# A change to a kernel

A Trainium2 kernel in raw Bass. Each change is traced through the code before it is run; then its result is given, and at the end why.

## The inputs

From the reference program:

~~~python
D_MODEL = 1024
BATCH = 1
SEQ = 256
DEPTH = 2
N_MIXERS = 2
N_A_LAYERS = (DEPTH + N_MIXERS - 1) // N_MIXERS
N_B_LAYERS = DEPTH // N_MIXERS
HG_HEADS = 8
HG_DK = D_MODEL // HG_HEADS
HG_DV = D_MODEL // HG_HEADS
HG_CHUNK = 128
LRU_WIDTH = D_MODEL
LRU_BLOCKS = 4
LRU_BW = LRU_WIDTH // LRU_BLOCKS
CONV_W = 4
CONV_LEFT = 2
LRU_C = 8.0
PEER_HEADS = 8
PEER_NKEYS = 128
PEER_NEXPERTS = PEER_NKEYS * PEER_NKEYS
PEER_DQ = 256
PEER_TOPK = 16
PEER_BLOCK = 128
EPS = 1e-6
DEEPNORM_ALPHA = (2 * DEPTH) ** 0.25
DEEPNORM_BETA = (8 * DEPTH) ** -0.25
LN_EPS = 1e-5
RMS_EPS = 1e-6
NUM_BUCKETS = 32
REL_MAX_DIST = 2048
REL_HEADS = 4
GDN_HEADS = 6
GDN_DK = 128
GDN_DV = 128
GDN_CONV = 4
GDN_CHUNK = 64
GDN_QK = GDN_HEADS * GDN_DK
GDN_V = GDN_HEADS * GDN_DV
SWA_CONFIGS = ((128, 1), (512, 4), (2048, 16))
SWA_GROUPS = len(SWA_CONFIGS)
SWA_HEADS = 4
SWA_HEAD_DIM = 64
SWA_BLOCK = 128
SWA_QKV = SWA_GROUPS * SWA_HEADS * SWA_HEAD_DIM
SWA_OUT = SWA_HEADS * SWA_HEAD_DIM
def setup_inputs(seed=0):
    out = dict(first_inputs(seed))
    for name, value in second_inputs(seed + 1).items():
        if name != "x":
            out[name + "_2"] = value
    return out
def setup_inputs(seed=0):
    import zlib
    import numpy as np
    out = dict(_drawn_inputs(seed))
    spreads = {}
    factors = {'norm_g': 2.822,
     'hg_norm_g': 7.714,
     'lru_b_a': 8.0,
     'lru_b_x': 8.0,
     'rel_bias_2': 5.798,
     'gdn_norm_w_2': 5.396,
     'diff_lambda_2': 8.0,
     'diff_norm_w_2': 7.075,
     'gla_b_gate_2': 7.167,
     'gla_norm_w_2': 7.266,
     'ffn_conv_b_2': 6.584}
    for name, (base, spread) in spreads.items():
        noise = np.random.default_rng([zlib.crc32(name.encode()), seed]).standard_normal(out[name].shape)
        drawn = base * np.exp(spread * noise) if base else spread * noise
        out[name] = jnp.asarray(drawn.astype(out[name].dtype))
    for name, factor in factors.items():
        out[name] = (out[name] * factor).astype(out[name].dtype)
    return out
~~~

## The kernel

This version passes the check below. Parts that the changes do not touch are left out, as marked.

~~~python
import math
from contextlib import ExitStack
import numpy as np
import concourse.bass as bass
from concourse import mybir
F32 = mybir.dt.float32
U32 = mybir.dt.uint32
ALU = mybir.AluOpType
ACT = mybir.ActivationFunctionType
AX = mybir.AxisListType
P = 128
T = 256
TT = T // P
D = 1024
DC = D // P
RING = 8
TILE = 1024
HG_HEADS = 8
LRU_BLOCKS = 4
PEER_HEADS = 8
# ... lines 21 to 38 left out
SKEW = 512
NEG = -1e30
PARAMS = [
# ... lines 42 to 48 left out
CONSTS = [
# ... lines 50 to 53 left out
def columns(table):
    at, out = 0, {}
    for name, n in table:
        out[name] = (at, n)
# ... lines 58 to 66 stand in the diff
]
STREAM_AT, STREAM_USED = columns(STREAM)
STREAM_TILES = -(-STREAM_USED // RING) * RING
# ... lines 70 to 72 left out
    def up(self, sem, by=1):
        self.count[id(sem)] = self.count.get(id(sem), 0) + by
        return self.count[id(sem)]
    def value(self, sem):
        return self.count.get(id(sem), 0)
def wide(ap, *shape):
# ... lines 79 to 85 stand in the diff
    ctx = ExitStack()
    with ctx:
        def sb(name, cols, dt=F32):
            return ctx.enter_context(nc.sbuf_tensor(name, [P, cols], dt))
        sems = {}
        def sem(name):
            if name not in sems:
                sems[name] = ctx.enter_context(nc.semaphore(name))
            return sems[name]
        X = sb("X", DC * T)
        H = sb("H", DC * T)
        ring = sb("ring", RING * TILE)
        BIG = sb("BIG", 128 * T)
        par = sb("par", n_params)
        con = sb("con", n_consts)
        mod = sb("mod", 2 * 6 * DC)
        coef = sb("coef", 112)
# ... lines 103 to 108 left out
        stat = sb("stat", 16)
        PA = ctx.enter_context(nc.psum_tensor("PA", [P, 4 * 512], F32))
        PB = ctx.enter_context(nc.psum_tensor("PB", [P, 4 * 512], F32))
        def p(name, i=0, n=None):
            at, size = pcol[name]
            return par[:, at + i:at + i + (size if n is None else n)]
        def c(name, i=0, n=None):
            at, size = ccol[name]
            return con[:, at + i:at + i + (size if n is None else n)]
        def big(at, n):
            return BIG[:, at:at + n]
        def chunks(ap, t=T):
            return ap.rearrange("p (c t) -> p c t", t=t)
        ident = c("ident")
# ... lines 123 to 128 stand in the diff
                    ("odd_in", 24), ("odd_out", DC), ("up1", 2 * FC)]
# ... lines 130 to 133 left out
        for d in range(2):
            HG.append(dict(chunks=DC, heads=HG_HEADS, v_made=d == 1,
                           q=big((0, 40 * T)[d], DC * T), v=big((24 * T, 8 * T)[d], DC * T),
                           logit=big((8 * T, 16 * T)[d], DC * T), k=big(48 * T, DC * T),
# ... lines 138 to 143 stand in the diff
                   gate=[big((16 + 8 * i) * T, 8 * T) for i in range(4)],
# ... lines 145 to 180 left out
        def _(sp):
            w = Tally()
            sp.dma_start(par[:, :], params_in).then_inc(sem("params_loaded"), 16)
            sp.dma_start(X[:, :], x_in).then_inc(sem("x_loaded"), 16)
            sp.dma_start(con[:, :], consts_in).then_inc(sem("consts_loaded"), 16)
            sp.dma_start(SM[:, :], small_in).then_inc(sem("small_loaded"), 16)
            def load(s, n):
# ... lines 188 to 194 stand in the diff
            sp.wait_ge(sem("result_ready"), w.up(sem("result_ready")))
            sp.dma_start(out, X[:, :]).then_inc(sem("result_stored"), 16)
            sp.wait_ge(sem("result_stored"), w.up(sem("result_stored"), 16))
        @block.tensor
        def _(pe):
            w = Tally()
            mm = nc.tensor.matmul
            def tile(n, it=0):
                pe.wait_ge(loaded[n % RING], (it + (n // RING + 1)) * 16)
                return ring[:, (n % RING) * TILE:(n % RING + 1) * TILE]
            def loop(n, body, peel=0):
                full = n // RING
                if full < 2 + (peel > 0):
                    for i in range(n):
                        body(i, 0)
                    return
                for i in range(RING * peel):
                    body(i, 0)
                with pe.Fori(peel, full) as it:
                    for i in range(RING):
                        body(i, it)
                for i in range(RING * full, n):
                    body(i, 0)
            def linear(name, src):
                r0, n = STREAM_AT[name]
                q0 = product_at[name][0]
                def body(i, it):
                    wt = tile(r0 + i, it)
                    if not isinstance(it, int) or q0 + i >= 4:
                        pe.wait_ge(taken, it * RING + (q0 + i - 3))
                    for k in range(DC):
                        ins = mm(product_slot(q0 + i), wt[:, k * P:(k + 1) * P],
                                 src[:, k * T:(k + 1) * T], start=k == 0, stop=k == DC - 1)
                    ins.then_inc(tile_done, 1)
                loop(n, body, peel=1 if q0 == 0 else 0)
# ... lines 230 to 244 stand in the diff
                return ins
# ... lines 246 to 248 left out
            def layer_norm():
                pe.wait_ge(sem("x_ready"), w.up(sem("x_ready")))
                column_sums(X[:, :], c("mean_d"), PA[:, 0:T]).then_inc(sem("mean_ready"), 1)
# ... lines 252 to 257 left out
            def decay_attention(cfg):
# ... lines 259 to 272 left out
                for lev in range(CROSS + 1):
                    dst = (PB, PA)[lev % 2]
# ... lines 275 to 301 left out
            def peer(layer):
# ... lines 303 to 305 left out
                r0, n = STREAM_AT[f"keys{layer}"]
# ... lines 307 to 341 left out
                r0, n = STREAM_AT[f"experts{layer}"]
                w0 = layer * NKEYS
                def up(r, i, it):
                    ut = tile(r0 + i, it)
                    for k in range(DC):
                        ins = mm(PB[:, (r % 4) * 512:(r % 4) * 512 + T], ut[:, k * P:(k + 1) * P],
                                 H[:, k * T:(k + 1) * T], start=k == 0, stop=k == DC - 1)
                    ins.then_inc(tile_done, 1)
# ... lines 350 to 367 left out
            def conv_ffn(i):
                linear(f"up{i}", X)
                r0, n = STREAM_AT[f"down{i}"]
                pe.wait_ge(sem("ffn_hidden_ready"), w.up(sem("ffn_hidden_ready")))
                for k in range(n):
                    wt = tile(r0 + k)
# ... lines 374 to 384 left out
            def even_mixer():
# ... lines 386 to 411 left out
                for h in range(GDN_HEADS):
                    if h >= 2:
                        pe.wait_ge(sem("decay_taken"), w.up(sem("decay_taken")))
                    dst = PB[:, (h % 2) * 512:(h % 2) * 512 + T]
# ... lines 416 to 425 left out
                for i, (a, b) in enumerate((("k", "k"), ("k", "q"))):
                    for j, (s, t) in enumerate(((0, 0), (0, 1), (1, 1))):
                        n = i * 3 + j
                        dst = (PA, PB)[n % 2]
# ... lines 430 to 544 left out
            def odd_mixer():
# ... lines 546 to 572 left out
                head_sums(4, e["sq"], c("mean_head"), PA).then_inc(sem("head_means"), 1)
                pe.wait_ge(sem("head_roots"), w.up(sem("head_roots")))
# ... lines 575 to 587 stand in the diff
            pe.wait_ge(sem("head_squares"), w.up(sem("head_squares")))
            head_sums(HG_HEADS, TMP, c("mean_head"), PA).then_inc(sem("head_means"), 1)
            pe.wait_ge(sem("head_roots"), w.up(sem("head_roots")))
# ... lines 591 to 602 stand in the diff
            all_taken("lru_in")
            r0, n = STREAM_AT["lru_gates"]
            for i in range(n):
                wt = tile(r0 + i)
                if i >= 2:
                    pe.wait_ge(sem("lru_gate_taken"), w.up(sem("lru_gate_taken")))
                for j in range(4):
                    m = (i % 2) * 4 + j
                    for k in range(2):
                        ins = mm(PA[:, (i % 2) * 1024 + j * T:(i % 2) * 1024 + (j + 1) * T],
                                 wt[:, (j * 2 + k) * P:(j * 2 + k + 1) * P],
                                 LRU["xc"][:, (2 * (m // 2) + k) * T:(2 * (m // 2) + k + 1) * T],
                                 start=k == 0, stop=k == 1)
                ins.then_inc(tile_done, 1)
            pe.wait_ge(sem("lru_gate_taken"), w.up(sem("lru_gate_taken")))
            pe.wait_ge(sem("lru_gate_taken"), w.up(sem("lru_gate_taken")))
# ... lines 619 to 638 stand in the diff
            conv_ffn(1)
            layer_norm()
        @block.scalar
        def _(act):
# ... lines 643 to 647 left out
            def evacuate(name, dst, func=ACT.Identity, first=0, last=None):
                q0, n = product_at[name]
                r0 = STREAM_AT[name][0]
                last = n if last is None else last
                if q0 + first > 0:
                    act.wait_ge(taken, q0 + first)
                def body(i, it):
                    act.wait_ge(tile_done, it * 8 + (r0 + i + 1))
                    fn(dst[:, bass.ds(it * (8 * T) + (i - first) * T, T)], product_slot(q0 + i),
                       func).then_inc(taken, 1)
# ... lines 658 to 668 left out
            def root(layer_norm=False):
                act.wait_ge(sem("mean_square_ready"), w.up(sem("mean_square_ready")))
                fn(inv[:, :], PA[:, 0:T], ACT.Sqrt,
                   bias=c("eps", 1 if layer_norm else 0, 1)).then_inc(sem("root_ready"), 1)
# ... lines 673 to 695 left out
            def peer(layer):
                evacuate(f"wq{layer}", big(0, 16 * T))
                r0, n = STREAM_AT[f"keys{layer}"]
# ... lines 699 to 718 left out
                r0, n = STREAM_AT[f"experts{layer}"]
# ... lines 720 to 823 left out
            def odd_mixer():
# ... lines 825 to 835 left out
                fn(e["g2"], e["g2"], ACT.Ln, bias=c("ones", 0, 1)).then_inc(sem("softplus_ln"), 1)
# ... lines 837 to 841 left out
                fn(stat[:, 8:10], stat[:, 6:8], ACT.Exp).then_inc(sem("lam_exp"), 1)
# ... lines 843 to 846 left out
                fn(e["sq"], PA[:, 0:4 * T], ACT.Sqrt, bias=c("eps", 0, 1)).then_inc(sem("head_roots"), 1)
            act.wait_ge(sem("params_loaded"), w.up(sem("params_loaded"), 16))
            act.wait_ge(sem("consts_loaded"), w.up(sem("consts_loaded"), 16))
            fn(coef[:, 0:DC], p("c", 0, DC), ACT.Silu).then_inc(sem("cond_ready"), 1)
            act.wait_ge(sem("lb_shifted"), w.up(sem("lb_shifted")))
            fn(coef[:, 40:48], coef[:, 40:48], ACT.Exp).then_inc(sem("lb_exp"), 1)
            act.wait_ge(sem("x_loaded"), w.up(sem("x_loaded"), 16))
            rms()
            evacuate("hg_in", big(0, 40 * T))
            all_taken("hg_in")
            fn(HG_G, HG_G, ACT.Silu).then_inc(sem("gate_silu"), 1)
            for d in range(2):
                cfg = HG[d]
                if d == 1:
                    act.wait_ge(sem("decay_out_taken"), w.up(sem("decay_out_taken")))
                logit = cfg["logit"] if d == 0 else chunks(cfg["logit"])[:, :, ::-1]
                fn(cfg["e"] if d == 0 else chunks(cfg["e"]), logit, ACT.Sigmoid)\
                    .then_inc(sem("gate_sigmoid"), 1)
                act.wait_ge(sem("gate_clamped"), w.up(sem("gate_clamped")))
                fn(cfg["e"], cfg["e"], ACT.Ln).then_inc(sem("log_gate"), 1)
# ... lines 867 to 875 stand in the diff
            fn(coef[:, 80:96], coef[:, 64:80], ACT.Abs).then_inc(sem("act_step"), 1)
            act.wait_ge(sem("act_step"), w.up(sem("act_step")))
            fn(coef[:, 80:96], coef[:, 80:96], ACT.Exp, scale=-1.0).then_inc(sem("act_step"), 1)
            act.wait_ge(sem("act_step"), w.up(sem("act_step")))
            fn(coef[:, 80:96], coef[:, 80:96], ACT.Ln, bias=c("ones", 0, 1)).then_inc(sem("softplus_ln"), 1)
            r0, n = STREAM_AT["lru_gates"]
            for i in range(n):
                d, kind, half = i // 4, (i // 2) % 2, i % 2
                act.wait_ge(tile_done, r0 + i + 1)
                for j in range(4):
                    m = half * 4 + j
                    ins = fn(LRU["gate"][d * 2 + kind][:, m * T:(m + 1) * T],
                             PA[:, half * 1024 + j * T:half * 1024 + (j + 1) * T], ACT.Sigmoid,
                             bias=p(("lru_b_a", "lru_b_x")[kind], d * DC + m, 1))
                ins.then_inc(sem("lru_gate_taken"), 1)
            for d in range(2):
                act.wait_ge(sem("log_a"), w.up(sem("log_a")))
                fn(LRU["a"], LRU["la"], ACT.Exp).then_inc(sem("lru_a"), 1)
                fn(LRU["m"], LRU["la"], ACT.Tanh, scale=-1.0).then_inc(sem("lru_tanh"), 1)
# ... lines 895 to 913 stand in the diff
            conv_ffn(1)
            act.wait_ge(sem("x_ready"), w.up(sem("x_ready")))
            layer_norm()
        @block.vector
        def _(dve):
            w = Tally()
            v = nc.vector
            tt, ts, stt = v.tensor_tensor, v.tensor_scalar, v.scalar_tensor_tensor
# ... lines 922 to 924 left out
            def loop(n, body):
                full = n // 8
                if full >= 2:
                    with dve.Fori(0, full) as it:
                        for i in range(8):
                            body(i, it)
                else:
                    full = 0
                for i in range(8 * full, n):
                    body(i, 0)
            def convolve(name, n, dst, weight, taps, shifts, bias):
                q0, r0 = product_at[name][0], STREAM_AT[name][0]
# ... lines 937 to 940 left out
                def body(i, it):
                    dve.wait_ge(tile_done, it * 8 + (r0 + i + 1))
                    ps = product_slot(q0 + i)
                    for q, tap in enumerate(order):
                        sh = taps[tap]
                        wc = weight(tap)[:, bass.ds(it * 8 + i, 1)]
                        out_ = dst[:, bass.ds(it * (8 * T) + (i * T + max(0, -sh)), T - abs(sh))]
                        src = ps[:, max(0, sh):T - max(0, -sh)]
                        if q:
                            dve.wait_ge(sem("conv_step"), it * (8 * per) + (s0 + i * per + q))
                            ins = stt(out_, src, wc, out_, ALU.mult, ALU.add)
                        elif bias is None:
                            ins = ts(out_, src, wc, None, ALU.mult)
                        else:
                            ins = ts(out_, src, wc, bias[:, bass.ds(it * 8 + i, 1)], ALU.mult, ALU.add)
                        ins.then_inc(sem("conv_step") if q < per else taken, 1)
                loop(n, body)
                w.up(sem("conv_step"), n * per)
            def add_product(name, gate=None):
                q0, n = product_at[name]
                r0 = STREAM_AT[name][0]
                dve.wait_ge(taken, q0)
                for m in range(n):
                    dve.wait_ge(tile_done, r0 + m + 1)
                    add_chunk(m, product_slot(q0 + m), gate).then_inc(taken, 1)
                dve.wait_ge(taken, q0 + n)
                v.tensor_copy(stat[:, 15:16], X[:, 0:1]).then_inc(sem("x_ready"), 1)
# ... lines 968 to 972 left out
            def add_sums(stream, gate=None):
                r0, n = STREAM_AT[stream]
                dve.wait_ge(tile_done, r0 + n)
                for m in range(DC):
                    ins = add_chunk(m, PA[:, m * T:(m + 1) * T], gate)
                ins.then_inc(sem("x_ready"), 1)
            def modulation(layer, sub, part):
                at = (layer * 6 + sub * 3 + part) * DC
                return mod[:, at:at + DC]
# ... lines 982 to 999 stand in the diff
                dve.wait_ge(sem("dve_step"), w.up(sem("dve_step")))
                tt(chunks(dst), chunks(X[:, :]), over(inv[:, :], DC), ALU.mult).then_inc(sem("dve_step"), 1)
                dve.wait_ge(sem("dve_step"), w.up(sem("dve_step")))
                for k in range(DC):
                    dk = dst[:, k * T:(k + 1) * T]
                    if shift is None:
                        ins = ts(dk, dk, gain[:, k:k + 1], None, ALU.mult)
# ... lines 1007 to 1009 left out
                    ins.then_inc(sem("dve_step"), 1)
                    dve.wait_ge(sem("dve_step"), w.up(sem("dve_step")))
# ... lines 1012 to 1019 left out
            def head_norm(o, sq, n, gain, gate):
                dve.wait_ge(sem("head_roots"), w.up(sem("head_roots")))
                v.reciprocal(sq, sq).then_inc(sem("dve_step"), 1)
                dve.wait_ge(sem("dve_step"), w.up(sem("dve_step")))
                tt(o, o, sq, ALU.mult).then_inc(sem("dve_step"), 1)
                dve.wait_ge(sem("dve_step"), w.up(sem("dve_step")))
# ... lines 1026 to 1038 left out
                ins.then_inc(sem("dve_step"), 1)
                dve.wait_ge(sem("dve_step"), w.up(sem("dve_step")))
            def decay_attention(cfg):
# ... lines 1042 to 1053 left out
                dve.wait_ge(sem("dve_step"), w.up(sem("dve_step")))
                diff(0)
                for lev in range(CROSS + 1):
# ... lines 1057 to 1065 left out
                    src = (PB, PA)[lev % 2]
# ... lines 1067 to 1078 left out
            def top16(scores, spare, n, width, val, idx):
                def row(a, i):
                    return a[:, i * width:(i + 1) * width]
                for half in range(2):
                    src = spare if half else scores
                    for i in range(n):
                        ins = v.max(val[:, i * 16 + half * 8:i * 16 + half * 8 + 8], row(src, i))
                    ins.then_inc(sem("dve_step"), 1)
                    dve.wait_ge(sem("dve_step"), w.up(sem("dve_step")))
# ... lines 1088 to 1092 left out
                    ins.then_inc(sem("dve_step"), 1)
                    dve.wait_ge(sem("dve_step"), w.up(sem("dve_step")))
# ... lines 1095 to 1100 left out
                    v.tensor_copy(IDX_F, idx).then_inc(sem("dve_step"), 1)
                    dve.wait_ge(sem("dve_step"), w.up(sem("dve_step")))
# ... lines 1103 to 1105 left out
                       wide(s[:, :, 1, :].unsqueeze(2), P, nh, TOPK, TOPK), ALU.add).then_inc(sem("dve_step"), 1)
                    dve.wait_ge(sem("dve_step"), w.up(sem("dve_step")))
                    top16(CAND, CAND_SPARE, nh, TOPK * TOPK, CVAL, cpos)
                    v.tensor_scalar(high, cpos, 4, None, ALU.logical_shift_right)
                    v.tensor_scalar(low, cpos, 15, None, ALU.bitwise_and).then_inc(sem("dve_step"), 1)
                    dve.wait_ge(sem("dve_step"), w.up(sem("dve_step")))
                    v.tensor_copy(HIGH_F, high)
                    v.tensor_copy(LOW_F, low).then_inc(sem("dve_step"), 1)
                    dve.wait_ge(sem("dve_step"), w.up(sem("dve_step")))
# ... lines 1115 to 1118 left out
                           ALU.is_equal).then_inc(sem("dve_step"), 1)
                        dve.wait_ge(sem("dve_step"), w.up(sem("dve_step")))
                        pick4 = PICK.rearrange("p (h k a) -> p h k a", k=TOPK, a=TOPK)
                        tt(pick4, pick4, wide(ids[:, :, side, :].unsqueeze(2), P, nh, TOPK, TOPK),
                           ALU.mult).then_inc(sem("dve_step"), 1)
                        dve.wait_ge(sem("dve_step"), w.up(sem("dve_step")))
                        v.tensor_reduce(chosen(t, side), pick, AX.X, ALU.add).then_inc(sem("dve_step"), 1)
                        dve.wait_ge(sem("dve_step"), w.up(sem("dve_step")))
# ... lines 1127 to 1130 left out
                    v.tensor_reduce(GSUM, gt, AX.X, ALU.add).then_inc(sem("dve_step"), 1)
                    dve.wait_ge(sem("dve_step"), w.up(sem("dve_step")))
                    v.reciprocal(GSUM, GSUM).then_inc(sem("dve_step"), 1)
                    dve.wait_ge(sem("dve_step"), w.up(sem("dve_step")))
# ... lines 1135 to 1186 left out
                            dve.wait_ge(sem("dve_step"), w.up(sem("dve_step")))
                            v.reduce_max(stat[:, 0:1], e["prob"], AX.X).then_inc(sem("dve_step"), 1)
                            dve.wait_ge(sem("dve_step"), w.up(sem("dve_step")))
# ... lines 1190 to 1192 left out
                            dve.wait_ge(sem("dve_step"), w.up(sem("dve_step")))
                            v.reduce_max(stat[:, 0:2], pr, AX.X).then_inc(sem("dve_step"), 1)
                            dve.wait_ge(sem("dve_step"), w.up(sem("dve_step")))
# ... lines 1196 to 1198 left out
                        v.reciprocal(stat[:, 2:2 + n], stat[:, 2:2 + n]).then_inc(sem("dve_step"), 1)
                        dve.wait_ge(sem("dve_step"), w.up(sem("dve_step")))
# ... lines 1201 to 1204 left out
                            tt(stat[:, 3:4], stat[:, 3:4], stat[:, 4:5], ALU.mult).then_inc(sem("dve_step"), 1)
                            dve.wait_ge(sem("dve_step"), w.up(sem("dve_step")))
                            ts(pr[:, 0, :], pr[:, 0, :], stat[:, 2:3], None, ALU.mult).then_inc(sem("dve_step"), 1)
                            dve.wait_ge(sem("dve_step"), w.up(sem("dve_step")))
                            stt(pr[:, 0, :], pr[:, 1, :], stat[:, 3:4], pr[:, 0, :], ALU.mult, ALU.add)\
                                .then_inc(sem("diff_weights"), 1)
            def even_mixer():
# ... lines 1212 to 1218 left out
                ins.then_inc(sem("dve_step"), 1)
                dve.wait_ge(sem("dve_step"), w.up(sem("dve_step")))
# ... lines 1221 to 1226 left out
                    v.reciprocal(e[y], e[y]).then_inc(sem("dve_step"), 1)
                    dve.wait_ge(sem("dve_step"), w.up(sem("dve_step")))
                    if i == 0:
                        ins = stt(e["q"], e["q"], float(P) ** -0.5, e[y], ALU.mult, ALU.mult)
                        ins.then_inc(sem("dve_step"), 1)
                        dve.wait_ge(sem("dve_step"), w.up(sem("dve_step")))
# ... lines 1233 to 1237 left out
                dve.wait_ge(sem("dve_step"), w.up(sem("dve_step")))
# ... lines 1239 to 1241 left out
                    ALU.mult, ALU.mult).then_inc(sem("dve_step"), 1)
                dve.wait_ge(sem("dve_step"), w.up(sem("dve_step")))
# ... lines 1244 to 1249 left out
                ins.then_inc(sem("dve_step"), 1)
                dve.wait_ge(sem("dve_step"), w.up(sem("dve_step")))
                for h in range(GDN_HEADS):
                    dve.wait_ge(sem("gam_row_psum"), w.up(sem("gam_row_psum")))
                    src, dt = PB[:, (h % 2) * 512:(h % 2) * 512 + T], e["dt"][:, h * 384:(h + 1) * 384]
# ... lines 1255 to 1263 left out
                for i in range(2):
                    for j in range(3):
                        n = i * 3 + j
                        dve.wait_ge(sem("pair_psum"), w.up(sem("pair_psum")))
                        src = chunks((PA, PB)[n % 2][:, 0:6 * P], P)
                        dcy = dts[:, :, j * P:(j + 1) * P]
                        if i == 0:
                            dst = chunks(e["m01"], P) if j == 1 else mt[:, :, 0 if j == 0 else 1, :]
                        else:
                            dst = chunks((e["qk0"], e["qk01"], e["qk1"])[j], P)
                        ins = tt(dst, src, dcy, ALU.mult)
                        if j != 1:
                            ins.then_inc(sem("dve_step"), 1)
                            dve.wait_ge(sem("dve_step"), w.up(sem("dve_step")))
                            ins = tt(dst, dst, up_incl, ALU.mult)
                            if i == 0:
                                ins.then_inc(sem("dve_step"), 1)
                                dve.wait_ge(sem("dve_step"), w.up(sem("dve_step")))
# ... lines 1282 to 1291 left out
                blocks(0).then_inc(sem("dve_step"), 1)
                dve.wait_ge(sem("dve_step"), w.up(sem("dve_step")))
                tt(x3, over(ident, 12), c3, ALU.subtract)
                tt(y3, over(ident, 12), ct3, ALU.subtract).then_inc(sem("dve_step"), 1)
                dve.wait_ge(sem("dve_step"), w.up(sem("dve_step")))
# ... lines 1297 to 1304 left out
                        ins.then_inc(sem("dve_step"), 1)
                        dve.wait_ge(sem("dve_step"), w.up(sem("dve_step")))
# ... lines 1307 to 1319 left out
            def odd_mixer():
# ... lines 1321 to 1330 left out
                dve.wait_ge(sem("dve_step"), w.up(sem("dve_step")))
                ts(GLA["e"], e["g1"], 1.0 / GLA_TAU, None, ALU.mult)
                ts(GLA["q"], GLA["q"], GLA_DK ** -0.5, None, ALU.mult).then_inc(sem("dve_step"), 1)
                dve.wait_ge(sem("dve_step"), w.up(sem("dve_step")))
# ... lines 1335 to 1340 left out
                dve.wait_ge(sem("dve_step"), w.up(sem("dve_step")))
                dve.wait_ge(sem("attention_tables_loaded"), w.up(sem("attention_tables_loaded"), 64))
                lv = e["lamv"].rearrange("p (a b c) -> p a b c", a=2, b=2)
                tt(lv[:, :, 0, :], lv[:, :, 0, :], lv[:, :, 1, :], ALU.mult).then_inc(sem("dve_step"), 1)
                dve.wait_ge(sem("dve_step"), w.up(sem("dve_step")))
                v.tensor_reduce(stat[:, 6:8], lv[:, :, 0, :], AX.X, ALU.add).then_inc(sem("lam_sums"), 1)
                dve.wait_ge(sem("lam_exp"), w.up(sem("lam_exp")))
                tt(stat[:, 4:5], stat[:, 9:10], stat[:, 8:9], ALU.subtract).then_inc(sem("dve_step"), 1)
                dve.wait_ge(sem("dve_step"), w.up(sem("dve_step")))
                ts(stat[:, 4:5], stat[:, 4:5], -LAM_INIT, None, ALU.add).then_inc(sem("dve_step"), 1)
                dve.wait_ge(sem("dve_step"), w.up(sem("dve_step")))
                attend("diff", e)
                head_norm(e["mix"][:, 0:4 * T], e["sq"], 4, lambda h: p("diff_norm_w"), None).then_inc(sem("dve_step"), 1)
                dve.wait_ge(sem("dve_step"), w.up(sem("dve_step")))
                v.tensor_copy(stat[:, 11:12], e["mix"][:, 0:1]).then_inc(sem("mix_ready"), 1)
# ... lines 1356 to 1359 left out
            tt(lb, p("hg_lb"), p("hg_lb"), ALU.subtract).then_inc(sem("lb_shifted"), 1)
            dve.wait_ge(sem("lb_exp"), w.up(sem("lb_exp")))
            v.reciprocal(om, lb).then_inc(sem("dve_step"), 1)
            dve.wait_ge(sem("dve_step"), w.up(sem("dve_step")))
            tt(lb, lb, om, ALU.mult).then_inc(sem("dve_step"), 1)
            dve.wait_ge(sem("dve_step"), w.up(sem("dve_step")))
            tt(lb, lb, lb, ALU.subtract).then_inc(sem("dve_step"), 1)
# ... lines 1367 to 1375 stand in the diff
                if d == 1:
# ... lines 1377 to 1387 left out
                ts(cfg["e"], cfg["k"], 2.0 ** -63, None, ALU.max).then_inc(sem("gate_clamped"), 1)
# ... lines 1389 to 1395 left out
                else:
                    tt(chunks(HG_MIX), chunks(HG_MIX), chunks(PA[:, :])[:, :, ::-1], ALU.add)\
                        .then_inc(sem("heads_ready"), 1)
                    dve.wait_ge(sem("heads_ready"), w.up(sem("heads_ready")))
# ... lines 1400 to 1408 stand in the diff
            convolve("lru_in", DC, LRU["xc"], lambda tap: p("lru_conv_w", tap * DC, DC),
# ... lines 1410 to 1412 left out
            stt(rate, nlam, 0.0, ln1, ALU.max, ALU.add).then_inc(sem("dve_step"), 1)
            dve.wait_ge(sem("dve_step"), w.up(sem("dve_step")))
            ts(rate, rate, -LRU_C, None, ALU.mult).then_inc(sem("dve_step"), 1)
# ... lines 1416 to 1418 left out
            for d in range(2):
# ... lines 1420 to 1427 left out
                tt(la, a, a, ALU.mult).then_inc(sem("dve_step"), 1)
                dve.wait_ge(sem("dve_step"), w.up(sem("dve_step")))
                stt(m_, la, 1.0, m_, ALU.add, ALU.mult).then_inc(sem("mult_square"), 1)
                dve.wait_ge(sem("mult_square"), w.up(sem("mult_square")))
                tt(la, LRU["gate"][2 * d + 1], LRU["xc"], ALU.mult).then_inc(sem("dve_step"), 1)
                dve.wait_ge(sem("dve_step"), w.up(sem("dve_step")))
                dve.wait_ge(sem("lru_mult"), w.up(sem("lru_mult")))
                tt(m_, m_, la, ALU.mult).then_inc(sem("dve_step"), 1)
                dve.wait_ge(sem("dve_step"), w.up(sem("dve_step")))
                for m in range(DC):
# ... lines 1438 to 1441 left out
                    ins = v.tensor_tensor_scan(h1, a1, u1, 0.0, ALU.mult, ALU.add)
                ins.then_inc(sem("dve_step"), 1)
                dve.wait_ge(sem("dve_step"), w.up(sem("dve_step")))
            tt(LRU["h0"], LRU["h0"], LRU["h1"], ALU.add).then_inc(sem("dve_step"), 1)
# ... lines 1446 to 1462 stand in the diff
            conv_ffn(1)
            layer_norm(3)
            dve.wait_ge(sem("x_normed"), w.up(sem("x_normed")))
            v.tensor_copy(stat[:, 12:13], X[:, 0:1]).then_inc(sem("result_ready"), 1)
# ... lines 1467 to 1477 stand in the diff
            pool.dma_start(ONEHOT, masks_in[:, MASK_BUCKET:MASK_BUCKET + SKEW])\
                .then_inc(sem("bias_loaded"), 16)
            pool.dma_start(e["low"], masks_in[:, MASK_LOW:MASK_LOW + PAIR_LEVELS * P])\
                .then_inc(sem("low_masks_loaded"), 16)
            pool.wait_ge(sem("bias_rows_taken"), w.up(sem("bias_rows_taken")))
            pool.dma_start(skew, ROWS).then_inc(sem("bias_rows_stored"), 16)
            pool.wait_ge(sem("bias_rows_stored"), w.up(sem("bias_rows_stored"), 16))
            pool.wait_ge(sem("gdn_out_psum"), w.up(sem("gdn_out_psum")))
# ... lines 1486 to 1491 stand in the diff
            pool.dma_start(e["neg"], masks_in[:, MASK_CAUSAL:MASK_CAUSAL + 2 * T])\
                .then_inc(sem("attention_tables_loaded"), 16)
            pool.dma_start(e["lamv"], lam_in).then_inc(sem("attention_tables_loaded"), 16)
def constants():
# ... lines 1496 to 1498 left out
    ones = np.ones((P, P))
# ... lines 1500 to 1507 left out
    consts = np.concatenate([np.asarray(parts[n], np.float32) for n, _ in CONSTS], 1)
# ... lines 1509 to 1524 left out
    masks = np.concatenate([low, swa.transpose(1, 0, 2, 3).reshape(P, -1),
                            causal.transpose(1, 0, 2).reshape(P, -1), onehot], 1)
    return consts, np.ascontiguousarray(masks, np.float32)
def tiles_of(w):
    k, m = w.shape
    return w.reshape(k // P, P, m // P, P).transpose(2, 1, 0, 3).reshape(m // P, P, -1)
def column_chunks(v):
    return v.reshape(-1, P).T
def lay_out(a):
    a = {k: np.asarray(v) for k, v in a.items()}
    f = np.float32
    tiles = np.zeros((STREAM_TILES, P, TILE), f)
    def put(name, arr):
# ... lines 1538 to 1544 stand in the diff
        up = a["peer_u"][l].reshape(NKEYS, NKEYS, DC, P).transpose(1, 3, 2, 0)
        down = a["peer_v"][l].reshape(NKEYS, NKEYS, D).transpose(1, 0, 2)
        tiles[at] = up[0].reshape(P, TILE)
        tiles[at + 1:at + n - 2:2] = up[1:].reshape(NKEYS - 1, P, TILE)
        tiles[at + 2:at + n - 1:2] = down[:-1]
        tiles[at + n - 1] = down[-1]
# ... lines 1551 to 1574 left out
    cols = {n: column_chunks(x) for n, x in vec.items()}
# ... lines 1576 to 1579 left out
    params = np.concatenate([cols[n] for n, _ in PARAMS], 1)
    def by_rows(w):
        return w.reshape(DC, P, -1).transpose(1, 0, 2).reshape(P, -1)
    gate = np.zeros((P, 2 * P), f)
    gate[:GATE_RANK] = a["gla_w_gate_2"][0]
    small = np.concatenate([by_rows(we[:, nba:nba + 12]), by_rows(wo[:, 24 * P:]), gate], 1)
    bias = np.zeros((P, 4, P), f)
    bias[:NUM_BUCKETS] = a["rel_bias_2"][:, :, None]
# ... lines 1588 to 1596 stand in the diff
    nc = _bacc.Bacc("TRN2", target_bir_lowering=False, num_devices=1)
    arrays = {n: np.ascontiguousarray(v) for n, v in lay_out(inputs).items()}
    args = [nc.dram_tensor(n, arrays[n].shape, F32, kind="ExternalInput").ap() for n in ORDER]
    skew = nc.dram_tensor("skew", (P, 4 * SKEW), F32, kind="Internal").ap()
    out = nc.dram_tensor("out", (P, DC * T), F32, kind="ExternalOutput").ap()
    build(nc, *args, skew, out)
# ... lines 1603 to 1605 left out
~~~

## The check

Each version is built for the chip and then run in the instruction-level simulator with its race detector on. The run must end, and the outputs must be finite and agree with the reference within bounds. A version can fail by a data race, a semaphore race, a deadlock, NaN or inf, wrong values, a read of memory that it has not written, or a refusal by the build. The simulator fills memory that was never written with NaN and refuses most reads of bytes that still belong to an earlier tile.

## Change 1, to the kernel above

~~~diff
--- before.py
+++ after.py
@@ -58,9 +58,9 @@
         at += n
     return out, at
 STREAM = [
-    ("ada0", 6 * DC), ("hg_in", 5 * DC), ("hg_out", DC), ("wq0", 2 * PEER_HEADS), ("keys0", 2),
+    ("hg_in", 5 * DC), ("hg_out", DC), ("wq0", 2 * PEER_HEADS), ("keys0", 2),
     ("experts0", 2 * NKEYS),
-    ("ada1", 6 * DC), ("lru_in", 2 * DC), ("lru_gates", 8), ("lru_out", DC),
+    ("lru_in", 2 * DC), ("lru_gates", 8), ("lru_out", DC),
     ("wq1", 2 * PEER_HEADS), ("keys1", 2), ("experts1", 2 * NKEYS),
     ("even_in", 42), ("even_out", DC), ("up0", 2 * FC), ("down0", FC),
     ("odd_in", 24), ("odd_out", DC), ("up1", 2 * FC), ("down1", FC),
@@ -79,7 +79,7 @@
     return ap.broadcast_to(list(shape))
 def over(ap, n):
     return wide(ap.unsqueeze(1), ap.shape[0], n, ap.shape[1])
-def build(nc, tiles, x_in, params_in, consts_in, small_in, masks_in, lam_in, bias_in, skew, out):
+def build(nc, tiles, ada_in, x_in, params_in, consts_in, small_in, masks_in, lam_in, bias_in, skew, out, stop=99):
     pcol, n_params = columns(PARAMS)
     ccol, n_consts = columns(CONSTS)
     scol, n_small = columns(SMALL)
@@ -123,6 +123,7 @@
         TMP = big(120 * T, DC * T)
         loaded = [sem(f"tile_loaded_{i}") for i in range(RING)]
         tile_done = sem("tile_done")
+        ada_loaded = [sem(f"ada_loaded_{i}") for i in range(DC)]
         taken = sem("product_taken")
         PRODUCTS = [("hg_in", 5 * DC), ("hg_out", DC), ("wq0", 16), ("lru_in", 16), ("lru_out", DC),
                     ("wq1", 16), ("even_in", 42), ("even_out", DC), ("up0", 2 * FC),
@@ -138,6 +139,7 @@
                            b=big(56 * T, DC * T), e=big(64 * T, DC * T), kh=big(72 * T, DC * T),
                            qh=big(80 * T, DC * T), at=big(88 * T, DC * T), ax=big(96 * T, 4 * T),
                            vt=big(100 * T, DC * T)))
+        ADA_RING, ADA_SUMS = big(40 * T, DC * TILE), big(72 * T, 12 * D)
         HG_G = big(32 * T, DC * T)
         HG_MIX = big(108 * T, DC * T)
         LRU = dict(xc=big(0, 8 * T), y=big(8 * T, 8 * T),
@@ -188,7 +190,9 @@
                 sp.dma_start(ring[:, s * TILE:(s + 1) * TILE], tiles[n]).then_inc(loaded[s], 16)
             for s in range(RING):
                 load(s, s)
-            with sp.Fori(1, STREAM_TILES // RING) as it:
+            ends = {1: "hg_out", 2: "experts0", 3: "lru_out", 4: "experts1", 5: "even_out", 6: "down0"}
+            used = sum(STREAM_AT[ends[stop]]) if stop in ends else STREAM_USED
+            with sp.Fori(1, -(-used // RING)) as it:
                 for s in range(RING):
                     sp.wait_ge(tile_done, it * RING + (s - RING + 1))
                     load(s, it * RING + s)
@@ -230,15 +234,12 @@
             def all_taken(name):
                 q0, n = product_at[name]
                 pe.wait_ge(taken, q0 + n)
-            def ada(layer):
-                r0, n = STREAM_AT[f"ada{layer}"]
-                def body(i, it):
-                    wt = tile(r0 + i, it)
-                    for k in range(DC):
-                        ins = mm(PA[:, bass.ds(it * RING + i, 1)], wt[:, k * P:(k + 1) * P],
-                                 coef[:, k:k + 1], start=k == 0, stop=k == DC - 1)
-                    ins.then_inc(tile_done, 1)
-                loop(n, body)
+            def ada(first, last):
+                pe.wait_ge(sem("ada_sums_ready"), last)
+                for m in range(first * DC, last * DC):
+                    ins = mm(PA[:, m:m + 1], ADA_SUMS[:, m * P:(m + 1) * P], c("ones", 0, 1),
+                             start=True, stop=True)
+                ins.then_inc(sem("ada_psum"), 1)
             def column_sums(squares, mat, dst):
                 for k in range(DC):
                     ins = mm(dst, mat, squares[:, k * T:(k + 1) * T], start=k == 0, stop=k == DC - 1)
@@ -575,13 +576,14 @@
                 pe.wait_ge(sem("mix_ready"), w.up(sem("mix_ready")))
                 linear("odd_out", e["mix"])
             pe.wait_ge(sem("consts_loaded"), w.up(sem("consts_loaded"), 16))
-            pe.wait_ge(sem("cond_ready"), w.up(sem("cond_ready")))
-            ada(0)
+            ada(0, 2)
             pe.wait_ge(sem("mod_ready"), w.up(sem("mod_ready")))
             rms()
             pe.wait_ge(sem("h_ready"), w.up(sem("h_ready")))
             linear("hg_in", H)
+            ada(2, 12)
             all_taken("hg_in")
+            pe.wait_ge(sem("mod_ready"), w.up(sem("mod_ready")))
             decay_attention(HG[0])
             pe.wait_ge(sem("decay_out_taken"), w.up(sem("decay_out_taken")))
             decay_attention(HG[1])
@@ -591,12 +593,14 @@
             pe.wait_ge(sem("mix_ready"), w.up(sem("mix_ready")))
             linear("hg_out", HG_MIX)
             pe.wait_ge(sem("x_ready"), w.up(sem("x_ready")))
+            if stop <= 1:
+                return
             rms()
             pe.wait_ge(sem("h_ready"), w.up(sem("h_ready")))
             peer(0)
             pe.wait_ge(sem("x_ready"), w.up(sem("x_ready")))
-            ada(1)
-            pe.wait_ge(sem("mod_ready"), w.up(sem("mod_ready")))
+            if stop <= 2:
+                return
             rms()
             pe.wait_ge(sem("h_ready"), w.up(sem("h_ready")))
             linear("lru_in", H)
@@ -619,20 +623,28 @@
             pe.wait_ge(sem("mix_ready"), w.up(sem("mix_ready")))
             linear("lru_out", LRU["h0"])
             pe.wait_ge(sem("x_ready"), w.up(sem("x_ready")))
+            if stop <= 3:
+                return
             rms()
             pe.wait_ge(sem("h_ready"), w.up(sem("h_ready")))
             peer(1)
             pe.wait_ge(sem("x_ready"), w.up(sem("x_ready")))
             rms()
             pe.wait_ge(sem("x_normed"), w.up(sem("x_normed")))
+            if stop <= 4:
+                return
             bias_rows()
             pe.wait_ge(sem("bias_rows_taken"), w.up(sem("bias_rows_taken")))
             even_mixer()
             layer_norm()
             pe.wait_ge(sem("x_normed"), w.up(sem("x_normed")))
+            if stop <= 5:
+                return
             conv_ffn(0)
             layer_norm()
             pe.wait_ge(sem("x_normed"), w.up(sem("x_normed")))
+            if stop <= 6:
+                return
             odd_mixer()
             layer_norm()
             pe.wait_ge(sem("x_normed"), w.up(sem("x_normed")))
@@ -867,9 +879,13 @@
                 decay_attention(cfg)
             head_norm(HG_MIX, TMP, HG_HEADS)
             act.wait_ge(sem("x_ready"), w.up(sem("x_ready")))
+            if stop <= 1:
+                return
             rms()
             peer(0)
             act.wait_ge(sem("x_ready"), w.up(sem("x_ready")))
+            if stop <= 2:
+                return
             rms()
             evacuate("lru_in", LRU["y"], ACT.Gelu_apprx_tanh, first=8)
             act.wait_ge(sem("lam_negated"), w.up(sem("lam_negated")))
@@ -895,19 +911,27 @@
                 act.wait_ge(sem("mult_square"), w.up(sem("mult_square")))
                 fn(LRU["m"], LRU["m"], ACT.Sqrt).then_inc(sem("lru_mult"), 1)
             act.wait_ge(sem("x_ready"), w.up(sem("x_ready")))
+            if stop <= 3:
+                return
             rms()
             peer(1)
             act.wait_ge(sem("x_ready"), w.up(sem("x_ready")))
             rms()
+            if stop <= 4:
+                return
             act.wait_ge(sem("bias_rows_psum"), w.up(sem("bias_rows_psum")))
             fn(ROWS, PA[:, :], ACT.Identity).then_inc(sem("bias_rows_taken"), 1)
             act.wait_ge(sem("bias_rows_stored"), w.up(sem("bias_rows_stored"), 16))
             even_mixer()
             act.wait_ge(sem("x_ready"), w.up(sem("x_ready")))
             layer_norm()
+            if stop <= 5:
+                return
             conv_ffn(0)
             act.wait_ge(sem("x_ready"), w.up(sem("x_ready")))
             layer_norm()
+            if stop <= 6:
+                return
             odd_mixer()
             act.wait_ge(sem("x_ready"), w.up(sem("x_ready")))
             layer_norm()
@@ -982,18 +1006,35 @@
             def gains(layer, sub):
                 at = 8 + (layer * 2 + sub) * DC
                 return coef[:, at:at + DC]
-            def modulate(layer):
-                r0, n = STREAM_AT[f"ada{layer}"]
-                dve.wait_ge(tile_done, r0 + n)
-                tt(mod[:, layer * 48:layer * 48 + 48], PA[:, 0:48],
-                   p("b_ada", layer * 48, 48), ALU.add).then_inc(sem("dve_step"), 1)
-                dve.wait_ge(sem("dve_step"), w.up(sem("dve_step")))
-                for sub in range(2):
-                    ins = stt(gains(layer, sub), modulation(layer, sub, 1), 1.0,
-                              p("norm_g", (layer * 2 + sub) * DC, DC), ALU.add, ALU.mult)
-                ins.then_inc(sem("dve_step"), 1)
-                dve.wait_ge(sem("dve_step"), w.up(sem("dve_step")))
-                v.tensor_copy(stat[:, 14:15], mod[:, 0:1]).then_inc(sem("mod_ready"), 1)
+            def ada(first, last):
+                def part(g):
+                    for k in range(DC):
+                        dve.wait_ge(ada_loaded[k], (g + 1) * 16)
+                        dst = ADA_SUMS[:, bass.ds(g * D, D)]
+                        src, cond = ADA_RING[:, k * TILE:(k + 1) * TILE], coef[:, k:k + 1]
+                        if k:
+                            dve.wait_ge(sem("ada_used"), g * DC + k)
+                            ins = stt(dst, src, cond, dst, ALU.mult, ALU.add)
+                        else:
+                            ins = ts(dst, src, cond, None, ALU.mult)
+                        ins.then_inc(sem("ada_used"), 1)
+                    dve.wait_ge(sem("ada_used"), g * DC + DC)
+                    v.tensor_copy(stat[:, 14:15], ADA_SUMS[:, 0:1]).then_inc(sem("ada_sums_ready"), 1)
+                with dve.Fori(first, last) as g:
+                    part(g)
+            def modulate(first, last):
+                dve.wait_ge(sem("ada_psum"), w.up(sem("ada_psum")))
+                cols = slice(first * DC, last * DC)
+                tt(mod[:, cols], PA[:, cols], p("b_ada", first * DC, (last - first) * DC), ALU.add)\
+                    .then_inc(sem("dve_step"), 1)
+                dve.wait_ge(sem("dve_step"), w.up(sem("dve_step")))
+                for layer in range(2):
+                    for sub in range(2):
+                        if first <= layer * 6 + sub * 3 + 1 < last:
+                            ins = stt(gains(layer, sub), modulation(layer, sub, 1), 1.0,
+                                      p("norm_g", (layer * 2 + sub) * DC, DC), ALU.add, ALU.mult)
+                ins.then_inc(sem("mod_ready"), 1)
+                dve.wait_ge(sem("mod_ready"), w.up(sem("mod_ready")))
             def normalize(dst, gain, shift, name):
                 dve.wait_ge(sem("root_ready"), w.up(sem("root_ready")))
                 v.reciprocal(inv[:, :], inv[:, :]).then_inc(sem("dve_step"), 1)
@@ -1367,9 +1408,13 @@
             dve.wait_ge(sem("dve_step"), w.up(sem("dve_step")))
             ts(om, lb, -1.0, 1.0, ALU.mult, ALU.add).then_inc(sem("dve_step"), 1)
             dve.wait_ge(sem("dve_step"), w.up(sem("dve_step")))
-            modulate(0)
+            dve.wait_ge(sem("cond_ready"), w.up(sem("cond_ready")))
+            ada(0, 2)
+            modulate(0, 2)
             dve.wait_ge(sem("x_loaded"), w.up(sem("x_loaded"), 16))
             normalize(H[:, :], gains(0, 0), modulation(0, 0, 0), "h_ready")
+            ada(2, 12)
+            modulate(2, 12)
             all_taken("hg_in")
             for d in range(2):
                 cfg = HG[d]
@@ -1400,9 +1445,15 @@
             head_norm(HG_MIX, TMP, HG_HEADS, lambda h: p("hg_norm_g", h, 1), HG_G)\
                 .then_inc(sem("mix_ready"), 1)
             add_product("hg_out", modulation(0, 0, 2))
+            if stop <= 1:
+                v.tensor_copy(stat[:, 12:13], X[:, 0:1]).then_inc(sem("result_ready"), 1)
+                return
             normalize(H[:, :], gains(0, 1), modulation(0, 1, 0), "h_ready")
             peer(0)
-            modulate(1)
+            if stop <= 2:
+                dve.wait_ge(sem("x_ready"), w.up(sem("x_ready"), 2))
+                v.tensor_copy(stat[:, 12:13], X[:, 0:1]).then_inc(sem("result_ready"), 1)
+                return
             normalize(H[:, :], gains(1, 0), modulation(1, 0, 0), "h_ready")
             nlam, ln1, rate = coef[:, 64:80], coef[:, 80:96], coef[:, 96:112]
             ts(nlam, p("lru_lam"), -1.0, None, ALU.mult).then_inc(sem("lam_negated"), 1)
@@ -1446,17 +1497,29 @@
             dve.wait_ge(sem("dve_step"), w.up(sem("dve_step")))
             tt(LRU["h0"], LRU["h0"], LRU["y"], ALU.mult).then_inc(sem("mix_ready"), 1)
             add_product("lru_out", modulation(1, 0, 2))
+            if stop <= 3:
+                v.tensor_copy(stat[:, 12:13], X[:, 0:1]).then_inc(sem("result_ready"), 1)
+                return
             normalize(H[:, :], gains(1, 1), modulation(1, 1, 0), "h_ready")
             peer(1)
             dve.wait_ge(sem("x_ready"), w.up(sem("x_ready"), 4))
             normalize(X[:, :], p("final_g"), None, "x_normed")
             dve.wait_ge(sem("x_normed"), w.up(sem("x_normed")))
+            if stop <= 4:
+                v.tensor_copy(stat[:, 12:13], X[:, 0:1]).then_inc(sem("result_ready"), 1)
+                return
             even_mixer()
             layer_norm(0)
             dve.wait_ge(sem("x_normed"), w.up(sem("x_normed")))
+            if stop <= 5:
+                v.tensor_copy(stat[:, 12:13], X[:, 0:1]).then_inc(sem("result_ready"), 1)
+                return
             conv_ffn(0)
             layer_norm(1)
             dve.wait_ge(sem("x_normed"), w.up(sem("x_normed")))
+            if stop <= 6:
+                v.tensor_copy(stat[:, 12:13], X[:, 0:1]).then_inc(sem("result_ready"), 1)
+                return
             odd_mixer()
             layer_norm(2)
             dve.wait_ge(sem("x_normed"), w.up(sem("x_normed")))
@@ -1467,11 +1530,22 @@
         @block.gpsimd
         def _(pool):
             w = Tally()
+            def load_ada(k, g):
+                pool.dma_start(ADA_RING[:, k * TILE:(k + 1) * TILE], ada_in[g, k])\
+                    .then_inc(ada_loaded[k], 16)
+            for k in range(DC):
+                load_ada(k, 0)
+            with pool.Fori(1, 12) as g:
+                for k in range(DC):
+                    pool.wait_ge(sem("ada_used"), g * DC + (k - DC + 1))
+                    load_ada(k, g)
             def attention_bias(dst, n_tiles=TT):
                 for t in range(n_tiles):
                     src = bass.AP(skew.tensor, 255 - P * t, [[4 * SKEW - 1, P], [SKEW, 4], [1, T]])
                     pool.dma_start(dst[:, t * 4 * T:(t + 1) * 4 * T].rearrange("p (h k) -> p h k", h=4),
                                    src).then_inc(sem("attention_tables_loaded"), 16)
+            if stop <= 4:
+                return
             e = EVEN
             pool.wait_ge(sem("x_normed"), w.up(sem("x_normed")))
             pool.dma_start(REL, bias_in).then_inc(sem("bias_loaded"), 16)
@@ -1486,6 +1560,8 @@
             attention_bias(e["bias"])
             pool.dma_start(e["neg"], masks_in[:, MASK_SWA:MASK_SWA + 6 * T])\
                 .then_inc(sem("attention_tables_loaded"), 16)
+            if stop <= 6:
+                return
             pool.wait_ge(sem("x_normed"), w.up(sem("x_normed"), 2))
             e = ODD
             attention_bias(e["bias"])
@@ -1538,7 +1614,6 @@
         at, n = STREAM_AT[name]
         tiles[at:at + n] = arr
     for l in range(2):
-        put(f"ada{l}", tiles_of(a["w_ada"][l]))
         put(f"wq{l}", tiles_of(a["peer_w_q"][l]))
         put(f"keys{l}", a["peer_keys"][l].reshape(2, 8, NKEYS, P).transpose(0, 3, 1, 2).reshape(2, P, TILE))
         at, n = STREAM_AT[f"experts{l}"]
@@ -1588,9 +1663,10 @@
     consts, masks = constants()
     x = a["x"][0].reshape(T, DC, P).transpose(2, 1, 0).reshape(P, -1)
     lam = np.repeat(a["diff_lambda_2"][0].reshape(1, -1), P, 0)
-    return {"tiles": tiles, "x": x, "params": params, "consts": consts, "small": small, "masks": masks,
+    ada = a["w_ada"].reshape(2, DC, P, 6, D).transpose(0, 3, 1, 2, 4).reshape(12, DC, P, D)
+    return {"tiles": tiles, "ada": ada, "x": x, "params": params, "consts": consts, "small": small, "masks": masks,
             "lam": lam, "bias": bias.reshape(P, -1)}
-ORDER = ["tiles", "x", "params", "consts", "small", "masks", "lam", "bias"]
+ORDER = ["tiles", "ada", "x", "params", "consts", "small", "masks", "lam", "bias"]
 def kernel(**inputs):
     import concourse.bacc as _bacc
     from concourse.bass_utils import run_bass_kernel_spmd as _run
~~~

### Trace

1. The diff, hunk by hunk.
 - `STREAM`: `ada0` and `ada1` (48 tiles each) leave the tile stream.
 - `build` gains `ada_in` and `stop=99`.
 - Eight semaphores `ada_loaded_i`; new names `ada_used`, `ada_sums_ready`, `ada_psum`.
 - `ADA_RING = big(40*T, DC*TILE)` and `ADA_SUMS = big(72*T, 12*D)`, both inside `BIG`.
 - Sync loader: the trip count comes from `used`.
 - PE: `ada(first, last)` reduces `ADA_SUMS` into PA columns `first*8` to `last*8`; `ada(0, 2)` runs before `rms`, `ada(2, 12)` after `linear("hg_in", H)`. The `cond_ready` wait and layer 1's `ada` with its `mod_ready` wait go.
 - ACT: only `stop` returns.
 - DVE: `ada` and `modulate` by range, a new `cond_ready` wait, `modulate(1)` gone.
 - Pool: 96 loads into `ADA_RING`.
 - Host: an `ada` array, and `ORDER` gains it.

2. Do the stream counts still fit? 48 is a multiple of `RING` = 8, so every later entry keeps its phase, and `hg_in` now starts at r0 = 0. With stop = 99, `used` is `STREAM_USED`; `-(-used // RING)` equals `STREAM_TILES // RING`. Removing the PE `ada` removes its 48 `tile_done` increments per layer together with the 48 tiles. All `r0` values come from the table, and the DVE wait `r0 + n` on those tiles goes too. The counts agree.

3. Does the host array match the sums? `w_ada` becomes (2, 8, 128, 6, 1024), transposed to (layer, part, chunk, partition, column), so `ada_in[g, k]` is [128, 1024] with g = layer*6 + part. Row block k meets `coef[:, k:k+1]`, the conditioning chunk k. PE then takes `ADA_SUMS[:, m*P:(m+1)*P]` as a [128, 128] stationary operand against a ones column, giving the partition sum for output column m. m = g*8 + j, the old order of `mod` and `b_ada`. Values are right if the data survive.

4. Pool against DVE. Pool's first eight loads carry g = 0. At g = 1, k = 0 it waits `ada_used` ≥ 1; at g = 6, k = 3 it waits 44, which is DVE's use of (5, 3); at g = 11, k = 7 it waits 88, the use of (10, 7). DVE waits `ada_loaded[k]` ≥ (g+1)*16: 16, then 32, finally 192. One load is in flight per semaphore, as the refill waits for the previous use. Inside a part, `ada_used` ≥ g*8 + k orders the chained `stt`. These two engines are ordered with each other on the ring.

5. PE and DVE handshakes. PE waits `ada_sums_ready` ≥ 2, issues 16 matmuls, increments `ada_psum` to 1; DVE reads PA[:, 0:16] and sets `mod_ready` to 1. The second range gives 12, 2 and 2. `modulate(0, 2)` fills gains for index 1 only; `modulate(2, 12)` takes 4, 7 and 10, so `ins` is always bound. The removed layer 1 `mod_ready` wait is replaced by the one ahead of `decay_attention(HG[0])`. `cond_ready` is raised by ACT before its `lb_shifted` wait, so no cycle appears. The last matmul's increment suffices, since the Trainium skill's TensorE page says matmuls complete in program order.

6. Could `ada(2, 12)` hit bank 0 of PA while ACT reads something there? The root read `PA[:, 0:T]` is ordered through `root_ready` and `h_ready`. The `hg_in` products go to `product_slot`, whose definition is left out. Whether they share bank 0 is not decided by the printed lines.

7. Who else writes `BIG` columns 40T to 120T during the long second range? `DC*TILE` is 8192 columns, or 32T, so `ADA_RING` covers 40T to 72T: slot k is at 40T + 4k*T, slot 6 at 64T to 68T and slot 7 at 68T to 72T. `ADA_SUMS` is 12288 columns, 72T to 120T; `TMP` at 120T is outside. `evacuate("hg_in", big(0, 40 * T))` ends at 40T, clear of the ring.

8. After that, ACT runs `all_taken("hg_in")`, Silu on `HG_G` (32T to 40T), and then for d = 0 `fn(cfg["e"] ..., logit, ACT.Sigmoid)`. `e=big(64*T, DC*T)` is 64T to 72T, exactly ring slots 6 and 7. Is anything holding this write until the ring is finished?

9. The d = 0 path: the `decay_out_taken` wait is under `if d == 1`. ACT's preceding waits are on `tile_done` and, by its name and PE's twin, on `taken`; `taken` in `hg_in` is raised by ACT itself. The `tile_done` values up to 40 come from PE's `linear("hg_in", H)`, which stands before `ada(2, 12)` in PE's queue and needs only `h_ready`. DVE raises `h_ready` before it enters its own `ada(2, 12)`. The first `gate_clamped` wait stands after the Sigmoid. ACT nowhere waits on `ada_used`, `ada_psum`, `ada_sums_ready` or `mod_ready` in the printed lines.

10. The time span. After `h_ready`, 40 stream tiles remain for PE, while DVE has 10 parts, 80 chunks, and Pool up to 9 or 10 refills per slot at 512 KiB each. ACT's Sigmoid can therefore run while DMAs write slots 6 and 7 and `stt` reads them. A Sigmoid value can be read as a weight, or a refill can overwrite `e`, which feeds the gate. In the old code these columns had no other user at this stage. The pair is unordered on every schedule in the sense of the semaphores.

11. DVE's own d = 0 writes (`k` at 48T, `b` at 56T) come after `modulate(2, 12)`, hence after PE has read `ADA_SUMS` and all loads have been used. PE's attention waits for `mod_ready` 2. These parts are closed; only ACT's branch is open.

12. Other places: the `stop` returns are not taken at 99. `BIG` does not grow; eleven extra semaphores are few, the full total being out of view. The new matmul reads fp32 SBUF and writes PSUM, which is legal.

13. Ranking: the ACT Sigmoid into 64T to 72T against Pool's DMA writes and DVE's reads of `ADA_RING` slots 6 and 7 has no ordering edge, and comes early. Wrong values could follow, but the race detector should meet the unordered access first. The `product_slot` question would yield the same class. The forecast is a data race.

Verdict before the run: it fails with a data race (chance of passing: 6 in 100).

### Result

The version failed with a data race.

~~~text
RaceCondition: Single-core race (core 0)
WRITE(BIG) without proper synchronization with prior op WRITE(BIG) that updates ada_loaded_6 to 176, but this WRITE only waited on ada_loaded_6 >= 32. The prior op is SDMA packets on SWDGE queue 0 (qPoolDynamic) engines 0,1,2,3,4,5,6,7,8,9,10,11,12,13,14,15 (#86 on engine 0).
Prior Instruction I-9512 :  PL DMACopy out=[dt.float32@BIG_set+16384:[[32768, 128], [1, 1024]], R64[Pool_bcreg0_lo:Pool_bcreg0_hi]] in=[dt.float32@ada_set:R[Pool_tmp_9510][[1024, 128], [1, 1024]], R64[Pool_bcreg0_lo:Pool_bcreg0_hi]] queue=qPoolDynamic mode=Copy oob_is_err=True cce_op=AluOpType.bypass single_packet=False ant_dge_precooked=False  update:S[ada_loaded_6]+=16
Current Instruction I-4217 : ACT Activation out=[dt.float32@BIG_set+16384:[[32768, 128], [1, 2048]]] in=[dt.float32@BIG_set+2048:[[32768, 128], [1, 2048]], 0, 1, 0] func=ActivationFunctionType.Sigmoid  update:S[gate_sigmoid]++1
~~~

## Trying a fix

Steps 8 to 10 found it: I-4217, ACT's Sigmoid, writes BIG+16384, slot 6 at 64T. Pool's I-9512 raises `ada_loaded_6` to 176 (g = 10); ACT is covered only to 32. ACT needs `mod_ready` 2. Step 6's bank question is open; PE's `all_taken` goes first.

~~~diff
--- before.py
+++ after.py
@@ -582,6 +582,6 @@
             pe.wait_ge(sem("h_ready"), w.up(sem("h_ready")))
             linear("hg_in", H)
+            all_taken("hg_in")
             ada(2, 12)
-            all_taken("hg_in")
             pe.wait_ge(sem("mod_ready"), w.up(sem("mod_ready")))
             decay_attention(HG[0])
@@ -868,4 +868,5 @@
             all_taken("hg_in")
             fn(HG_G, HG_G, ACT.Silu).then_inc(sem("gate_silu"), 1)
+            act.wait_ge(sem("mod_ready"), w.up(sem("mod_ready"), 2))
             for d in range(2):
                 cfg = HG[d]
~~~

The second `mod_ready` follows all `ada_loaded` waits, the last ring use and PE's reads of `ADA_SUMS`, so the Sigmoid then owns 64T to 72T. ACT has already evacuated `hg_in`, so neither the new wait nor PE's earlier `all_taken` closes a cycle. The swap also puts the `ada` matmuls behind ACT's reads of the `hg_in` products. What remains is a left-out use of `mod_ready` or of these columns, which seems unlikely. Chance of passing: 87 in 100.

The patched version passed the check.

The pass confirms that the Sigmoid no longer races; the patched version was not run on a chip. The new wait cures the fault and gives up the overlap of the d = 0 Sigmoid with `ada(2, 12)`. The swap on PE guesses at the left-out `product_slot`. It is not proven to be needed, and it may be more order than the program requires: PE's `ada` matmuls now also wait until ACT has taken the `hg_in` products.

## Why change 1 failed

Columns lent to other work may be written again only when the write is ordered, directly or through a chain of waits, after the last borrowed use of them. A wait on another engine's earlier work does not give that order. Before the change the printed lines showed no other use of these columns ahead of this Sigmoid, so it needed no such wait.

The rule comes from the message and the code. The Trainium skill's architecture overview calls unsynced concurrent access to the same memory a real hazard, so the result on a chip can be wrong: a late load can overwrite the gate values (not run).

The trace in hindsight. The forecast was right. Steps 7 to 9 decided it. Steps 7 and 8 hold, and so does the conclusion of step 9. Its words "needs only `h_ready`" are too narrow: the body of `linear` also waits on the tile loads and on `taken`, but neither wait depends on the borrowed work. The message bears out the first of the two conflicts in step 13; the conflict with DVE's reads is not named, and the same wait removes it. Step 6's doubt stays open: the patched version moves `all_taken("hg_in")` ahead of `ada(2, 12)`, so its pass does not show whether the earlier order was unsafe. Step 10's possible wrong values were not run.

To carry over. When a change borrows part of a shared buffer for work that now overlaps a later phase, list each engine's first write to those columns in that phase and find the wait that places it after the last borrowed use. Here ACT's waits on `tile_done` and `taken` did not hold it until the borrowed work was over.
